# A change to a kernel

A Trainium2 kernel in raw Bass. Each change is traced through the code before it is run; then its result is given, and at the end why.

## The inputs

From the reference program:

~~~python
D_MODEL = 1024
BATCH = 1
SEQ = 512
DEPTH = 2
HEAD_DIM = 64
ATTN_HEADS = (D_MODEL // 2) // HEAD_DIM
ATTN_KV_HEADS = ATTN_HEADS // 4
WINDOW = 128
ATTN_BLOCK = 128
ROPE_THETA = 10000.0
CONV_CH = D_MODEL // 2
CONV_WIDTH = 3
Q_W = ATTN_HEADS * HEAD_DIM
KV_W = ATTN_KV_HEADS * HEAD_DIM
EVEN_IN_W = Q_W + 2 * KV_W + 3 * CONV_CH
EVEN_MIX_W = Q_W + CONV_CH
DN_HEAD_DIM = 128
DN_HEADS = D_MODEL // DN_HEAD_DIM
DN_W = DN_HEADS * DN_HEAD_DIM
DN_CONV_WIDTH = 4
DN_CHUNK = 64
ODD_IN_W = 4 * DN_W + 2 * DN_HEADS
D_FF = -(-8 * D_MODEL // (3 * 256)) * 256
EPS = 1e-6
N_EVEN = (DEPTH + 1) // 2
N_ODD = DEPTH // 2
kernel_name = 'hybrid_swa_shortconv_gdn_block'
_drawn_inputs = setup_inputs
def setup_inputs(seed: int = 0) -> dict:
    key = jax.random.key(seed)
    ks = jax.random.split(key, 20)
    nrm = lambda k_, shape, scale: jax.random.normal(k_, shape, jnp.float32) * scale
    dt = jnp.exp(jax.random.uniform(ks[12], (N_ODD, DN_HEADS), jnp.float32,
                                    np.log(1e-3), np.log(1e-1)))
    return {
        'x': nrm(ks[0], (BATCH, SEQ, D_MODEL), 1.0),
        'even_norm': 1.0 + nrm(ks[1], (N_EVEN, D_MODEL), 0.02),
        'even_w_in': nrm(ks[2], (N_EVEN, D_MODEL, EVEN_IN_W), D_MODEL ** -0.5),
        'even_q_gain': 1.0 + nrm(ks[3], (N_EVEN, HEAD_DIM), 0.02),
        'even_k_gain': 1.0 + nrm(ks[4], (N_EVEN, HEAD_DIM), 0.02),
        'even_sinks': nrm(ks[5], (N_EVEN, ATTN_HEADS), 0.5),
        'even_conv_w': nrm(ks[6], (N_EVEN, CONV_WIDTH, CONV_CH), CONV_WIDTH ** -0.5),
        'even_w_out': nrm(ks[7], (N_EVEN, EVEN_MIX_W, D_MODEL), EVEN_MIX_W ** -0.5),
        'odd_norm': 1.0 + nrm(ks[8], (N_ODD, D_MODEL), 0.02),
        'odd_w_in': nrm(ks[9], (N_ODD, D_MODEL, ODD_IN_W), D_MODEL ** -0.5),
        'odd_conv_w': nrm(ks[10], (N_ODD, DN_CONV_WIDTH, 3 * DN_W), DN_CONV_WIDTH ** -0.5),
        'odd_a_log': jnp.log(jax.random.uniform(ks[11], (N_ODD, DN_HEADS), jnp.float32, 1.0, 16.0)),
        'odd_dt_bias': dt + jnp.log(-jnp.expm1(-dt)),
        'odd_o_gain': 1.0 + nrm(ks[13], (N_ODD, DN_HEAD_DIM), 0.02),
        'odd_w_out': nrm(ks[14], (N_ODD, DN_W, D_MODEL), DN_W ** -0.5),
        'ffn_norm': 1.0 + nrm(ks[15], (DEPTH, D_MODEL), 0.02),
        'ffn_w_gate_up': nrm(ks[16], (DEPTH, D_MODEL, 2 * D_FF), D_MODEL ** -0.5),
        'ffn_w_down': nrm(ks[17], (DEPTH, D_FF, D_MODEL), D_FF ** -0.5),
    }
def setup_inputs(seed=0):
    import zlib
    import numpy as np
    out = dict(_drawn_inputs(seed))
    spreads = {}
    factors = {'even_q_gain': 8.0,
     'even_k_gain': 8.0,
     'even_sinks': 64.0,
     'odd_norm': 4.319,
     'odd_o_gain': 17.691,
     'ffn_norm': 2.963}
    for name, (base, spread) in spreads.items():
        noise = np.random.default_rng([zlib.crc32(name.encode()), seed]).standard_normal(out[name].shape)
        drawn = base * np.exp(spread * noise) if base else spread * noise
        out[name] = __import__('jax').numpy.asarray(drawn.astype(out[name].dtype))
    for name, factor in factors.items():
        out[name] = (out[name] * factor).astype(out[name].dtype)
    return out
~~~

## The kernel

This version passes the check below. Parts that the changes do not touch are left out, as marked.

~~~python
from contextlib import ExitStack
import numpy as np
import concourse.bass as bass
from concourse import mybir
F32 = mybir.dt.float32
F32R = mybir.dt.float32r
U32 = mybir.dt.uint32
ALU = mybir.AluOpType
ACT = mybir.ActivationFunctionType
AX = mybir.AxisListType
P = 128
# ... lines 12 to 36 stand in the diff
E_OUT0 = E_IN0 + 18
E_GU0 = E_OUT0 + 8
# ... lines 39 to 45 stand in the diff
C0_HALF, C0_ROT, C0_SUP = 3 * P, 4 * P, 5 * P
C0_COS = 6 * P
C0_SIN = C0_COS + T
C0_NEG = C0_SIN + T
# ... lines 50 to 63 left out
H_TAP, H_G, H_GC, H_BETA, H_NBETA, H_N = 0, 12, 16, 20, 24, 28
class Steps:
    def __init__(self, sem, names):
        self.sem = sem
# ... lines 68 to 74 stand in the diff
        def sem(name):
            return ctx.enter_context(nc.semaphore(name))
        x = sb("x", [P, KT, T])
        mov_hi = sb("mov_hi", [P, KT, T], F32R)
        mov_lo = sb("mov_lo", [P, KT, T], F32R)
        raw = sb("raw", [P, RING, SLOT])
        w_hi = sb("w_hi", [P, 2, SLOT], F32R)
        w_lo = sb("w_lo", [P, 2, SLOT], F32R)
# ... lines 83 to 112 left out
        mix = sb0("mix", [P, KT, T])
# ... lines 114 to 135 left out
        W = sb("W", [P, 2, 2, P])
# ... lines 137 to 139 left out
        R = sb("R", [P, 2, 2, P])
        V = sb("V", [P, 2, 2, P])
        Y = sb("Y", [P, 2, P])
# ... lines 143 to 149 left out
        HP = sb("HP", [P, DN_HEADS, H_N])
        ors = sb("ors", [P, T])
        osq, og = sq[:, 0, :], sq[:, 1, :]
        dno = sb("dno", [P, KT, T])
# ... lines 154 to 157 left out
        bank = [ctx.enter_context(nc.psum_tensor(f"bank{i}", [P, T], F32)) for i in range(8)]
        def c_(at, layer=0, n=P):
            return (cst0, cst1)[layer][:, at:at + n]
# ... lines 161 to 174 left out
        unit_loaded = [sem(f"unit_loaded{i}") for i in range(RING)]
        w_hi_ready = sem("w_hi_ready")
        w_lo_ready = sem("w_lo_ready")
# ... lines 178 to 183 stand in the diff
        norm_sum = sem("norm_sum")
        rstd_log = sem("rstd_log")
        rstd_ready = sem("rstd_ready")
# ... lines 187 to 234 left out
        sc_vec = Steps(sem("sc_vec"), "vn0 S0 r1 vn1 S1 r2 vn2 S2 r3 vn3 gain out")
        sc_act = Steps(sem("sc_act"), "sq log rs")
        block = ctx.enter_context(nc.Block())
        def step(eng, of, n, name):
            if not isinstance(n, int) or n >= 0:
                eng.wait_ge(of.sem, of.after(n, name))
        def many(eng, s, n):
            if not isinstance(n, int) or n > 0:
# ... lines 243 to 248 left out
        def _(sp):
            def load(unit0, rounds, src, kt):
                if not (isinstance(rounds, int) and unit0 + RING * rounds < RING):
                    sp.wait_ge(w_lo_ready, unit0 - RING + 1 + RING * rounds)
                slot = unit0 % RING
                sp.dma_start(raw[:, slot, 0:kt * UW], src).then_inc(unit_loaded[slot], 16)
            def phase(unit0, w, kt, rounds):
                with sp.Fori(0, rounds) as i:
                    for n in range(RING):
                        load(unit0 + n, i, w[4 * i + n], kt)
            for n in range(IN0_UNITS):
                load(U_IN0 + n, 0, w_in0[n], KT)
            phase(U_OUT0, w_out0, KT, 2)
# ... lines 262 to 268 stand in the diff
        def _(pe):
            def unit_ap(w, unit0):
                return w[:, unit0 % 2, :].rearrange("p (k n) -> p k n", n=UW)
            def hi_passes(dst, unit0, src_hi, src_lo, ks, first, each=None):
                w = unit_ap(w_hi, unit0)
                for n, k in enumerate(ks):
                    if each:
                        each(n)
                    pe.matmul(dst, w[:, k, :], src_hi[:, k, :], start=first and n == 0, stop=False)
                    pe.matmul(dst, w[:, k, :], src_lo[:, k, :], start=False, stop=False)
            def lo_passes(dst, unit0, src_hi, ks, last):
                w = unit_ap(w_lo, unit0)
                for n, k in enumerate(ks):
                    mm = pe.matmul(dst, w[:, k, :], src_hi[:, k, :], start=False,
                                   stop=last and n == len(ks) - 1)
                return mm
            def project(dst, unit0, rounds, ks=range(KT), src_hi=mov_hi, src_lo=mov_lo, first=True,
                        last=True, each=None):
                pe.wait_ge(w_hi_ready, unit0 + 1 + RING * rounds)
                hi_passes(dst, unit0, src_hi, src_lo, ks, first, each)
                pe.wait_ge(w_lo_ready, unit0 + 1 + RING * rounds)
                lo_passes(dst, unit0, src_hi, ks, last).then_inc(passes, 1)
            def filled(fill):
                return lambda n: pe.wait_ge(lo_ready, 8 * fill + n + 1)
# ... lines 293 to 304 left out
            def turn_v():
                pe.wait_ge(taken, E_IN0 + 6)
                pe.wait_ge(rstd_ready, 1)
                for b in range(NB):
                    mm = pe.transpose(bank[7][:, b * P:(b + 1) * P], vT[:, b * P:(b + 1) * P], ident[0])
                mm.then_inc(v_turned, 1)
            def scores(n):
# ... lines 312 to 316 left out
                for t in range(4):
# ... lines 318 to 321 left out
                    mm = pe.matmul(bank[5 + g][:, t * P:(t + 1) * P], q, qk[rows, 4, b * P:(b + 1) * P],
                                   start=True, stop=True)
                mm.then_inc(scored, 1)
            def turn_probs(n):
# ... lines 326 to 328 left out
                for t in range(4):
                    mm = pe.transpose(bank[7][:, t * P:(t + 1) * P], prob[:, n % 2, t, :], ident[0])
                mm.then_inc(turned, 1)
            def pv(n):
# ... lines 333 to 337 left out
                for t in range(4):
# ... lines 339 to 341 left out
                    mm = pe.matmul(y[rows, t * P:(t + 1) * P], vtok[:, b, rows],
                                   probT[:, n % 2, 1, t, :], start=b == 0, stop=True)
                mm.then_inc(pv_done, 1)
# ... lines 345 to 365 left out
            def out_project(u0, e0, fill, order):
                for m in range(KT):
                    pe.wait_ge(taken, e0 + max(m - 1, 0))
                    project(bank[m % 2][:], u0 + m, 0, ks=order, each=filled(fill) if m == 0 else None)
            out_project(U_OUT0, E_OUT0, 1, MIX_ORDER)
            def ffn(u_gu, e_gu, u_down, e_down, z, fill, blk0):
                def gate_up(unit0, rounds, e_at, first=False):
                    for t in range(4):
                        if not first:
                            pe.wait_ge(taken, e_at + t + 1)
# ... lines 376 to 379 left out
                pe.wait_ge(taken, e_gu)
# ... lines 381 to 383 left out
                pe.wait_ge(taken, e_down)
                pe.wait_ge(act_lo_ready, 2 * (blk0 + 11))
                with pe.Fori(0, 4) as i:
                    for m in range(2):
                        for half in range(2):
                            if half == 0:
                                pe.wait_ge(taken, e_down + m - 1 + 2 * i)
                            part = slice(half * FH, (half + 1) * FH)
                            project(bank[m][:], u_down + 2 * m + half, i, range(FH),
                                    act_hi[:, part, :], act_lo[:, part, :],
                                    first=half == 0, last=half == 1)
            ffn(U_GU0, E_GU0, U_DOWN0, E_DOWN0, 1, 2, 0)
            pe.wait_ge(taken, E_IN1)
            pe.wait_ge(prm_loaded, 16)
            for k in range(KT):
                pe.wait_ge(gt_x, k + 1)
                pe.matmul(bank[6][0:16, :], prm[:, R_BA + 16 * k:R_BA + 16 * (k + 1)],
                          (gam, gamL)[k % 2][:].rearrange("p c n -> p (c n)"), start=k == 0,
                          stop=k == KT - 1).then_inc(gt_x_used, 1)
# ... lines 403 to 405 left out
            for c in range(NB):
                mm = pe.transpose(bank[5][:, 16 * c:16 * (c + 1)], ba[:, c * P:(c + 1) * P],
                                  cst1[0:16, C_ID:C_ID + 16])
            mm.then_inc(gt_pe.sem, 1)
# ... lines 410 to 413 left out
            def project_quarter(n, j):
                tile, part = divmod(j, 4)
                dst = bank[tile % 2][:]
                if part == 0:
                    if not isinstance(n, int) or n or tile > 1:
                        pe.wait_ge(taken, E_IN1 - 1 + tile + 4 * n)
                    pe.wait_ge(w_hi_ready, U_IN1 + tile + 1 + 4 * n)
                if part < 3:
                    ks = (range(0, 3), range(3, 6), range(6, 8))[part]
                    hi_passes(dst, U_IN1 + tile, mov_hi, mov_lo, ks, first=part == 0,
                              each=(lambda _, k0=ks[0]: pe.wait_ge(lo_ready, 8 * 3 + k0 + len(ks)))
                              if isinstance(n, int) and n == 0 and tile == 0 else None)
                else:
                    pe.wait_ge(w_lo_ready, U_IN1 + tile + 1 + 4 * n)
                    lo_passes(dst, U_IN1 + tile, mov_hi, range(KT), last=True).then_inc(passes, 1)
# ... lines 429 to 434 left out
            def prep_rows(n, par):
                step(pe, pr_act, n, "lnk")
                for c in range(NB):
                    mm = pe.matmul(bank[4][:, c * P:(c + 1) * P],
                                   hp[:, par, H_G + c:H_G + c + 1].to_broadcast([P, P]), upper[1],
                                   start=True, stop=True)
                mm.then_inc(pr_pe.sem, 1)
            def prep_gram(n, par):
                step(pe, pr_vec, n, "kn")
                for c in range(NB):
                    kc = qkv[:, par, 1, c * P:(c + 1) * P]
                    mm = pe.matmul(bank[5][:, c * P:(c + 1) * P], kc, kc, start=True, stop=True)
                mm.then_inc(pr_pe.sem, 1)
            def prep_turn_a(n):
                step(pe, pr_vec, n, "A3")
                for c in range(NB):
                    mm = pe.transpose(bank[5][:, c * P:(c + 1) * P], nA[:, c, :], ident[1])
                mm.then_inc(pr_pe.sem, 1)
            def prep_qk(n, par):
                step(pe, pr_act, n, "eR")
                step(pe, pr_vec, n, "qn")
                for c in range(NB):
                    mm = pe.matmul(bank[4][:, c * P:(c + 1) * P], qkv[:, par, 1, c * P:(c + 1) * P],
                                   qkv[:, par, 0, c * P:(c + 1) * P], start=True, stop=True)
                mm.then_inc(pr_pe.sem, 1)
            def prep_turn_kv(n, par, part):
                step(pe, pr_vec, n, "WT" if part == 1 else "att")
                dst = bank[5] if part == 1 else bank[4]
                for c in range(NB):
                    mm = pe.transpose(dst[:, c * P:(c + 1) * P], qkv[:, par, part, c * P:(c + 1) * P],
                                      ident[1])
                mm.then_inc(pr_pe.sem, 1)
            def inv_y(n, par, lvl):
# ... lines 468 to 472 left out
                for q in range(2):
                    mm = pe.matmul(bank[2][:, q * P:(q + 1) * P], W[:, par, q, :], R[:, par, q, :],
                                   start=True, stop=True)
                mm.then_inc(iv_pe.sem, 1)
            def inv_z(n, par, lvl):
# ... lines 478 to 483 left out
                for q in range(2):
                    mm = pe.matmul(bank[2][:, (q + 2) * P:(q + 3) * P], V[:, par, q, :], Y[:, q, :],
                                   start=True, stop=True)
                mm.then_inc(iv_pe.sem, 1)
                for q in range(2):
                    mm = pe.matmul(bank[3][:, q * P:(q + 1) * P], Y[:, q, :], V[:, par, q, :],
                                   start=True, stop=True)
                mm.then_inc(iv_pe.sem, 1)
            def scan_k(n, par, c):
                step(pe, sc_vec, n, f"S{c - 1}")
                pe.matmul(bank[6][:, 0:P], kd[:, par, c * P:(c + 1) * P], S[:], start=True,
                          stop=True).then_inc(sc_pe.sem, 1)
            def scan_v(n, par, c):
# ... lines 497 to 500 left out
                else:
                    step(pe, sc_vec, n, f"r{c}")
# ... lines 503 to 505 left out
            def scan_o(n, par, c):
                if c == 0:
                    step(pe, sc_vec, n - 1, "gain")
                    step(pe, pr_pool, n, "qd")
                step(pe, sc_vec, n, f"vn{c}")
# ... lines 511 to 513 left out
                mm = pe.matmul(o, vn[:], attT[:, par, c, :], start=c == 0, stop=True)
                if c < NB - 1:
                    mm = pe.matmul(bank[6][:, 2 * P:3 * P], kdec[:, par, c, :], vn[:], start=True,
                                   stop=True)
                mm.then_inc(sc_pe.sem, 1)
# ... lines 519 to 524 stand in the diff
                    if proj:
# ... lines 526 to 531 stand in the diff
                        if j in INV_Y:
                            inv_y(n - 2, par, INV_Y.index(j) + 1)
                        if j in INV_Z:
                            inv_z(n - 2, par, INV_Z.index(j) + 1)
# ... lines 536 to 544 left out
                    if prep:
# ... lines 546 to 551 left out
                        if j == 12:
                            prep_qk(n - 1, other)
                        if j == 13:
                            prep_turn_kv(n - 1, other, 1)
# ... lines 556 to 562 stand in the diff
            def gain_col(z, m):
                return prm[:, bass.ds(R_GAIN + 8 * z + m, 1)]
            def lo_of_x(count, lo, hi, xm, gain):
                dve.wait_ge(hi_ready, count)
                dve.scalar_tensor_tensor(out=lo, in0=xm, scalar=gain, in1=hi.bitcast(F32),
                                         op0=ALU.mult, op1=ALU.subtract).then_inc(lo_ready, 1)
            def fill_from_x(fill, z):
                for m in range(KT):
                    lo_of_x(8 * fill + m + 1, mov_lo[:, m, :], mov_hi[:, m, :], x[:, m, :],
                            gain_col(z, m))
            def fill_from(fill, n, src, k):
                dve.wait_ge(hi_ready, 8 * fill + n + 1)
                dve.tensor_tensor(mov_lo[:, k, :], src[:, k, :], mov_hi[:, k, :].bitcast(F32),
                                  ALU.subtract).then_inc(lo_ready, 1)
            dve.wait_ge(prm_loaded, 16)
            fill_from_x(0, 0)
# ... lines 579 to 592 left out
            def head_rope(n):
# ... lines 594 to 599 left out
                dve.tensor_tensor(qk[:, n, :], rope_c[:, n % 2, :], rope_s[:],
                                  ALU.add).then_inc(hd_rope.sem, 1)
            def take_conv(n):
                grp, r = divmod(n - 6, 6)
                kind, t = divmod(r, 2)
                c = 2 * grp + t
                dve.wait_ge(passes, n + 1)
                src = bank[n % 2][:]
                if kind == 0:
                    dve.tensor_tensor(gate_c[:, t, :], src, rstd2[:], ALU.mult).then_inc(taken, 1)
                elif kind == 1:
                    step(dve, cc_vec, c - 2, "tap2")
                    dve.wait_ge(pad0, 2)
                    dve.wait_ge(taken, n - 1)
                    dve.tensor_tensor(cx[:, t, 2:T + 2], src, gate_c[:, t, :],
                                      ALU.mult).then_inc(taken, 1)
                else:
                    dve.wait_ge(cc_scale, c + 1)
                    dve.tensor_tensor(mix[:, 4 + c, :], src, conv0[:, t, :],
                                      ALU.mult).then_inc(taken, 1)
            def conv_taps(c):
                dve.wait_ge(cc_tap, c + 1)
                t = c % 2
                for j in (1, 2):
                    if j == 2:
                        step(dve, cc_vec, c, "tap1")
                    dve.scalar_tensor_tensor(out=conv0[:, t, :], in0=cx[:, t, j:j + T],
                                             scalar=prm[:, R_CONV0 + 3 * c + j:R_CONV0 + 3 * c + j + 1],
                                             in1=conv0[:, t, :], op0=ALU.mult,
                                             op1=ALU.add).then_inc(cc_vec.sem, 1)
            def softmax_max(n):
# ... lines 631 to 645 left out
                dve.tensor_tensor(sgap[:, r, :], prm[:, R_SINK + 4 * g:R_SINK + 4 * g + 4], nmx[:, r, :],
                                  ALU.add).then_inc(sm_max.sem, 1)
            def softmax_den(n):
                r = n % 2
                step(dve, sm_exp, n, "sink")
                dve.tensor_tensor(den2[:, r, :], den[:, r, :], esink[:, r, :],
                                  ALU.add).then_inc(sm_den.sem, 1)
# ... lines 653 to 661 left out
            for n in range(18):
                if 9 <= n <= 16:
                    softmax_den(n - 9)
                if n < 6:
                    dve.wait_ge(passes, n + 1)
                    dst = qk[:, n, :] if n < 5 else vT[:]
                    dve.tensor_tensor(dst, bank[n % 2][:], rstd[:], ALU.mult).then_inc(taken, 1)
# ... lines 669 to 682 left out
            def residual(xm, src, npass):
                dve.wait_ge(passes, npass)
                dve.tensor_tensor(xm, src, xm, ALU.add).then_inc(taken, 1)
            def out_project(u0, z, fill):
                for m in range(KT):
                    residual(x[:, m, :], bank[m % 2][:], u0 + m + 1)
                fill_from_x(fill, z)
            def ffn(u_gu, e_gu, u_down, e_down, z, blk0, nz, fill):
                def block_(u0, blk, at, e_at):
                    for t in range(2):
                        dve.wait_ge(passes, u0 + t + 1)
                        many(dve, gated, 2 * blk + t - 1)
                        dve.tensor_tensor(gs[:, t, :], bank[t][:], rstd[:], ALU.mult).then_inc(taken, 1)
                    for t in range(2):
                        dve.wait_ge(passes, u0 + 3 + t)
                        many(dve, act_lo_ready, 2 * blk + t - 1)
                        dve.tensor_tensor(us[:, t, :], bank[2 + t][:], rstd[:], ALU.mult).then_inc(taken, 1)
                        dve.wait_ge(silu_g, 2 * blk + t + 1)
                        dve.wait_ge(taken, e_at + 3 + t)
# ... lines 702 to 713 left out
                with dve.Fori(0, 4) as i:
                    for m in range(2):
                        at = bass.ds(2 * i + m, 1)
# ... lines 717 to 729 left out
            dve.wait_ge(passes, U_IN1)
            for k in range(KT):
                many(dve, gt_x_used, k - 1)
                dve.wait_ge(taken, E_IN1)
                dve.tensor_scalar((gam, gamL)[k % 2][:].rearrange("p c n -> p (c n)"), x[:, k, :],
                                  gain_col(2, k), None, ALU.mult).then_inc(gt_x, 1)
            for j in range(3):
                dve.memset(u[:, j, 0:3], 0.0).then_inc(zeroed, 1)
            dve.wait_ge(gt_x_used, KT)
# ... lines 739 to 769 left out
            def take(n, tile):
                dve.wait_ge(passes, U_IN1 + tile + 1 + 4 * n)
                src = bank[tile % 2][:]
                if tile < 3:
# ... lines 774 to 776 left out
                    dst = u[:, tile, 3:T + 3]
                else:
                    dst = dno[:, bass.ds(n, 1), :].rearrange("p a n -> p (a n)")
                dve.tensor_tensor(dst, src, rstd[:], ALU.mult).then_inc(taken, 1)
            def conv_tap(n, par, part, j):
# ... lines 782 to 785 left out
                dve.scalar_tensor_tensor(out=qkv[:, par, part, :], in0=u[:, part, j:j + T],
                                         scalar=hp[:, par, H_TAP + 4 * part + j:H_TAP + 4 * part + j + 1],
                                         in1=qkv[:, par, part, :], op0=ALU.mult,
                                         op1=ALU.add).then_inc(taps.sem, 1)
# ... lines 790 to 872 left out
            def scan(ins):
                ins.then_inc(sc_vec.sem, 1)
            def scan_r(n, par, c):
# ... lines 876 to 878 left out
                scan(dve.scalar_tensor_tensor(out=R1[:], in0=bank[6][:, 0:P],
                                              scalar=betab[:, par, c:c + 1], in1=bv[:, par, c, :],
                                              op0=ALU.mult, op1=ALU.add))
# ... lines 882 to 885 left out
            def scan_s(n, par, c):
# ... lines 887 to 889 left out
                else:
                    scan(dve.scalar_tensor_tensor(out=S[:], in0=S[:], scalar=decb[:, par, c:c + 1],
                                                  in1=bank[6][:, 2 * P:3 * P], op0=ALU.mult,
                                                  op1=ALU.add))
            def scan_gain(n):
                step(dve, sc_act, n, "sq")
                step(dve, silu, n + 1, "z")
                step(dve, sc_vec, n - 1, "out")
                z = dno[:, bass.ds(n, 1), :].rearrange("p a n -> p (a n)")
                scan(dve.scalar_tensor_tensor(out=og, in0=bank[7][:], scalar=prm[:, R_OG:R_OG + 1],
                                              in1=z, op0=ALU.mult, op1=ALU.mult))
            def scan_out(n):
                step(dve, sc_act, n, "rs")
                step(dve, sc_vec, n, "gain")
                z = dno[:, bass.ds(n, 1), :].rearrange("p a n -> p (a n)")
                scan(dve.tensor_tensor(z, og, ors[:], ALU.mult))
            def period(n, par, rounds, proj_, prep_, inv, scan_):
                other = 1 - par
                if proj_:
                    step(dve, taps, n - 2, "v3")
                    step(dve, pr_vec, n - 2, "beta")
# ... lines 911 to 916 stand in the diff
                        if j in INV_Z:
                            inv_x(n - 2, par, INV_Z.index(j) + 1)
                    if scan_:
# ... lines 920 to 946 left out
                    if proj_ and j % 4 == 3:
                        take(n, j // 4)
                    if proj_ and j in TAPS:
# ... lines 950 to 959 stand in the diff
            def exp_table():
                act.preload_act_table_set("natural_log_exp_and_others")
            def silu_table():
                act.preload_act_table_set("silu_and_others")
            act.dma_start(prm[:], params).then_inc(prm_loaded, 16)
            for j in range(4):
                act.dma_start(flat(x[:, 2 * j:2 * j + 2, :]), xT[:, 2 * T * j:2 * T * (j + 1)]
                              ).then_inc(x_loaded[j], 16)
            act.dma_start(kpt[:], kept).then_inc(kept_loaded, 16)
            act.dma_start(cst0[:], consts0).then_inc(cst_loaded, 16)
            exp_table()
            def split(unit0, rounds=0):
# ... lines 972 to 978 stand in the diff
                act.activation(hi, xm, ACT.Copy, scale=gain).then_inc(hi_ready, 1)
            def gain_col(z, m):
                return prm[:, bass.ds(R_GAIN + 8 * z + m, 1)]
            def fill_from(src, k):
                act.activation(mov_hi[:, k, :], src[:, k, :], ACT.Copy).then_inc(hi_ready, 1)
            def sq_free(z, m_abs):
                many(act, added.sem, 9 * z + m_abs)
            def square_x(m, xm):
                act.activation(sq[:, m % 2, :], xm, ACT.Square).then_inc(squared, 1)
            def rstd_of(z):
                act.wait_ge(norm_sum, z + 1)
                act.activation(rstd[:], bank[7][:], ACT.Ln, bias=eps_col,
                               scale=1.0 / D).then_inc(rstd_log, 1)
                act.wait_ge(rstd_log, z + 1)
                act.activation(rstd[:], rstd[:], ACT.Exp, scale=-0.5).then_inc(rstd_ready, 1)
            act.wait_ge(prm_loaded, 16)
            for m in range(KT):
                act.wait_ge(x_loaded[m // 2], 16)
                round_x(mov_hi[:, m, :], x[:, m, :], gain_col(0, m))
                if m == 0:
                    split(0)
            for m in range(KT):
                sq_free(0, m)
                square_x(m, x[:, m, :])
            split(1)
            act.wait_ge(kept_loaded, 16)
            rstd_of(0)
            def head_square(n):
                act.wait_ge(taken, n + 1)
# ... lines 1008 to 1016 left out
            def first_tap(c):
                n = 8 + c if c < 2 else 12 + c
                act.wait_ge(taken, n + 1)
                many(act, taken, 10 + c - 2 + 1 if c > 1 else 0)
# ... lines 1021 to 1034 left out
            for n in range(18):
                split(n + 2)
# ... lines 1037 to 1052 left out
            act.wait_ge(passes, U_OUT0)
            act.wait_ge(taken, E_OUT0)
            for k in MIX_ORDER[0:4]:
                fill_from(mix, k)
            act.wait_ge(pv_done, 8)
            act.activation(mix[:, 0:4, 3 * P:4 * P], chunks(bank[3][:]), ACT.Copy).then_inc(y_copied, 1)
# ... lines 1059 to 1073 stand in the diff
                        split(unit0 + t + 2, rounds)
                        act.wait_ge(taken, e_at + t + 1)
                        act.activation(gs[:, t, :], gs[:, t, :], ACT.Silu).then_inc(silu_g, 1)
                    for t in range(2):
                        split(unit0 + t + 4, rounds)
                        act.wait_ge(gated, 2 * blk + t + 1)
                        act.activation(at(t), us[:, t, :], ACT.Copy).then_inc(act_hi_ready, 1)
                def down_(unit0, rounds, at, e_at, m_at):
                    for m in range(2):
                        for half in range(2):
                            if unit0 + 2 * m + half + 2 < U_END:
                                split(unit0 + 2 * m + half + 2, rounds)
                        xm = x[:, at(m), :].rearrange("p a n -> p (a n)")
                        if nz is not None:
                            sq_free(nz, m_at + m)
                        act.wait_ge(taken, e_at + m + 1)
                        if nz is None:
                            act.dma_start(outT[at(m), :, :].rearrange("a p n -> p (a n)"),
                                          xm).then_inc(out_done, 16)
                        else:
                            round_x(mov_hi[:, at(m), :].rearrange("p a n -> p (a n)"), xm,
                                    gain_col(nz, m_at + m))
                            square_x(m, xm)
# ... lines 1097 to 1107 left out
                if nz is not None:
                    rstd_of(nz)
            out_project(U_OUT0, E_OUT0, 1)
            ffn(U_GU0, E_GU0, U_DOWN0, E_DOWN0, 0, 2)
            act.wait_ge(passes, U_IN1)
            act.dma_start(cst1[:], consts1).then_inc(cst_loaded, 16)
# ... lines 1114 to 1120 left out
            def first_tap1(n, par, part):
                act.wait_ge(fetched, n + 1)
                act.wait_ge(taken, E_IN1 + part + 1 + 4 * n)
# ... lines 1124 to 1152 left out
            def scan_norm(n):
                step(act, sc_pe, n, "sum")
                step(act, sc_vec, n - 1, "out")
# ... lines 1156 to 1159 left out
            def period(n, par, rounds, proj_, prep_, inv, scan_):
                other = 1 - par
                if prep_:
                    prep_norms(n - 1)
# ... lines 1164 to 1171 stand in the diff
                if proj_:
                    split(U_IN1 + 4, n)
                    first_tap1(n, par, 2)
                if scan_:
                    scan_square(n - 3)
                    scan_norm(n - 3)
                if proj_ or prep_:
                    silu_table()
                    if isinstance(n, int) and n == 0:
                        act.nop().then_inc(silu.sem, 1)
                    else:
                        act.wait_ge(taken, E_IN1 + 4 * n)
                        z = dno[:, bass.ds(n - 1, 1), :].rearrange("p a n -> p (a n)")
                        act.activation(z, z, ACT.Silu).then_inc(silu.sem, 1)
                    if proj_:
                        for part, name in enumerate("qkv"):
                            step(act, taps, n, name + "3")
                            act.activation(qkv[:, par, part, :], qkv[:, par, part, :],
                                           ACT.Silu).then_inc(silu.sem, 1)
                            if name == "k":
# ... lines 1192 to 1203 stand in the diff
        def _(pool):
            def add_squares(z):
                many(pool, norm_sum, z)
                pool.memset(sqsum[:], 0.0).then_inc(added.sem, 1)
            def add_square(z, m, m_abs):
                pool.wait_ge(squared, 8 * z + m_abs + 1)
                pool.wait_ge(added.sem, 9 * z + 1 + m_abs)
# ... lines 1211 to 1217 stand in the diff
            split(0)
            add_squares(0)
            for m in range(KT):
                add_square(0, m, m)
            split(1)
# ... lines 1223 to 1236 left out
            for n in range(18):
                split(n + 2)
# ... lines 1239 to 1244 left out
            def out_project(u0, z):
                add_squares(z)
                for m in range(KT):
                    split(u0 + m + 2)
                    add_square(z, m, m)
            def ffn(u_gu, u_down, nz):
                def down_(unit0, rounds, m_at):
                    for m in range(2):
                        for half in range(2):
                            if unit0 + 2 * m + half + 2 < U_END:
                                split(unit0 + 2 * m + half + 2, rounds)
                        if nz is not None:
                            add_square(nz, m, m_at + m)
                for t in range(4):
                    split(u_gu + t + 2)
                if nz is not None:
                    add_squares(nz)
                with pool.Fori(0, 9) as i:
                    for t in range(4):
                        split(u_gu + 4 + t + 2, i)
                for t in range(4):
                    split(u_gu + 40 + t + 2)
# ... lines 1267 to 1269 left out
            out_project(U_OUT0, 1)
# ... lines 1271 to 1279 left out
            def prep_mt(n, par):
# ... lines 1281 to 1284 left out
                prep(pool.tensor_tensor(MT[:, par], MT[:, par], over_chunks(ident[1], 2), ALU.add))
# ... lines 1286 to 1293 left out
            def period(n, par, rounds, proj_, prep_, inv, scan_):
                other = 1 - par
                if proj_:
                    split(U_IN1 + 2, n)
                if prep_:
# ... lines 1299 to 1304 stand in the diff
                    split(U_IN1 + 4, n)
                if prep_:
# ... lines 1307 to 1316 stand in the diff
INV_Z = (1, 4, 7, 9, 12, 15)
# ... lines 1318 to 1323 stand in the diff
    period(1, 1, 0, True, True, False, False)
    period(2, 0, 1, True, True, True, False)
    period(3, 1, 1, True, True, True, True)
# ... lines 1327 to 1332 left out
def constants():
    f = np.float32
    i = np.arange(P)
    kept = np.zeros((P, K_N), f)
    kept[:, K_ONES:K_ONES + P] = 1
    kept[:, K_EPS] = EPS
# ... lines 1339 to 1358 left out
    for lvl in range(1, 7):
# ... lines 1360 to 1362 left out
        at = P * (lvl - 1)
        c1[:, C1_OFF + at:C1_OFF + at + P] = row // s ^ 1 == col // s
        c1[:, C1_DIAG + at:C1_DIAG + at + P] = same & np.where(even, row >= col, row <= col)
    return kept, c0, c1
def units(w, kt):
    n = w.shape[1] // UW
    return np.ascontiguousarray(w.reshape(kt, P, n, UW).transpose(2, 1, 0, 3)).reshape(n, P, kt * UW)
def kernel(**inputs):
# ... lines 1371 to 1373 left out
    cols = lambda v: v.reshape(-1, P).T
    rows = lambda v: np.broadcast_to(v.reshape(1, -1), (P, v.size))
    heads = [h for t in range(4) for h in (t, t + 4)]
    w = a["even_w_in"][0]
    w_q = w[:, 0:512].reshape(D, 8, HEAD)[:, heads].reshape(D, 512)
    w_kv = w[:, 512:768]
    gate_b, gate_c, xin = w[:, 768:1280], w[:, 1280:1792], w[:, 1792:2304]
    w_in0 = np.concatenate([w_q, w_kv] + [m[:, 2 * P * g:2 * P * (g + 1)] for g in range(2)
# ... lines 1382 to 1388 stand in the diff
        return np.concatenate([g, u], 2).reshape(D, 2 * FF)
    def down(m):
        return np.ascontiguousarray(m.reshape(2, FH, P, KT, UW).transpose(3, 0, 2, 1, 4)
                                    ).reshape(DOWN_UNITS, P, FH * UW)
    params = np.concatenate([
# ... lines 1394 to 1396 left out
        a["even_conv_w"][0].reshape(3, 4, P).transpose(2, 1, 0).reshape(P, 12),
        rows(a["odd_a_log"][0]), rows(a["odd_dt_bias"][0]), a["odd_o_gain"][0][:, None],
        a["odd_conv_w"][0].reshape(4, 3, DN_HEADS, P).transpose(3, 2, 1, 0).reshape(P, 96),
        w1[:, 4 * D:].reshape(KT, P, 16).transpose(1, 0, 2).reshape(P, 128),
    ], 1)
    kept, consts0, consts1 = constants()
    arrays = {
        "xT": a["x"][0].T.reshape(KT, P, T).transpose(1, 0, 2).reshape(P, KT * T),
        "params": params,
# ... lines 1406 to 1412 stand in the diff
    aps = []
    for name, v in arrays.items():
        arrays[name] = np.ascontiguousarray(v)
        aps.append(nc.dram_tensor(name, v.shape, F32, kind="ExternalInput").ap())
    outT = nc.dram_tensor("outT", (KT, P, T), F32, kind="ExternalOutput").ap()
    trunk(nc, *aps, outT)
    r = run(nc, [arrays], core_ids=[0])
    return np.ascontiguousarray(r.results[0]["outT"].reshape(D, T).T).reshape(1, T, D)
~~~

## The check

Each version is built for the chip and then run in the instruction-level simulator with its race detector on. The run must end, and the outputs must be finite and agree with the reference within bounds. A version can fail by a data race, a semaphore race, a deadlock, NaN or inf, wrong values, a read of memory that it has not written, or a refusal by the build. The simulator fills memory that was never written with NaN and refuses most reads of bytes that still belong to an earlier tile.

## Change 1, to the kernel above

~~~diff
--- before.py
+++ after.py
@@ -12,25 +12,28 @@
 T = 512
 D = 1024
 KT = D // P
+DN_HEADS = 8
 HEAD = 64
 NB = T // P
 FF = 2816
 FT = FF // P
 FH = FT // 2
 UW = P
-DN_HEADS = 8
 EPS = 1e-6
 RING = 4
 SLOT = FH * UW
 NEG = -1e30
-IN0_UNITS, OUT_UNITS, GU_UNITS, DOWN_UNITS, IN1_UNITS = 18, 8, 44, 16, 32
+IN0_UNITS, OUT_UNITS, GU_UNITS, DOWN_UNITS, IN1_UNITS, LATE_UNITS = 18, 8, 44, 16, 32, 4
+EARLY = 5
+LATE = DN_HEADS - EARLY
 U_IN0 = 0
 U_OUT0 = U_IN0 + IN0_UNITS
 U_GU0 = U_OUT0 + OUT_UNITS
 U_DOWN0 = U_GU0 + GU_UNITS
 U_IN1 = U_DOWN0 + DOWN_UNITS
 U_OUT1 = U_IN1 + IN1_UNITS
-U_GU1 = U_OUT1 + OUT_UNITS
+U_LATE = U_OUT1 + OUT_UNITS
+U_GU1 = U_LATE + LATE_UNITS
 U_DOWN1 = U_GU1 + GU_UNITS
 U_END = U_DOWN1 + DOWN_UNITS
 E_IN0 = 0
@@ -39,7 +42,8 @@
 E_DOWN0 = E_GU0 + 44
 E_IN1 = E_DOWN0 + 8
 E_OUT1 = E_IN1 + 32
-E_GU1 = E_OUT1 + 8
+E_LATE = E_OUT1 + 8
+E_GU1 = E_LATE + 8
 E_DOWN1 = E_GU1 + 44
 K_ONES, K_EPS, K_N = 0, P, P + 1
 C_ID, C_UP, C_LOW = 0, P, 2 * P
@@ -68,7 +72,7 @@
         self.names = names.split()
     def after(self, n, step):
         return n * len(self.names) + self.names.index(step) + 1
-def trunk(nc, xT, params, kept, consts0, consts1, w_in0, w_out0, w_gu0, w_down0, w_in1, w_out1, w_gu1, w_down1, outT):
+def trunk(nc, xT, params, kept, consts0, consts1, w_in0, w_out0, w_gu0, w_down0, w_in1, w_early1, w_late1, w_gu1, w_down1, outT):
     with ExitStack() as ctx:
         def sb(name, shape, dt=F32):
             return ctx.enter_context(nc.sbuf_tensor(name, shape, dt))
@@ -178,6 +182,7 @@
         hi_ready = sem("hi_ready")
         lo_ready = sem("lo_ready")
         passes = sem("passes")
+        late_half = sem("late_half")
         taken = sem("taken")
         squared = sem("squared")
         added = Steps(sem("added"), "zero t0 t1 t2 t3 t4 t5 t6 t7")
@@ -262,7 +267,8 @@
             phase(U_GU0, w_gu0, KT, 11)
             phase(U_DOWN0, w_down0, FH, 4)
             phase(U_IN1, w_in1, KT, 8)
-            phase(U_OUT1, w_out1, KT, 2)
+            phase(U_OUT1, w_early1, EARLY, 2)
+            phase(U_LATE, w_late1, 2 * LATE, 1)
             phase(U_GU1, w_gu1, KT, 11)
             phase(U_DOWN1, w_down1, FH, 4)
         @block.tensor
@@ -519,6 +525,40 @@
             def scan_sum(n):
                 step(pe, sc_act, n, "sq")
                 pe.matmul(bank[6][:], ones, osq, start=True, stop=True).then_inc(sc_pe.sem, 1)
+            def early_piece(m, piece):
+                hi_ks, lo_ks = EARLY_PIECES[piece]
+                dst = bank[m % 2][:]
+                if piece == 0:
+                    if m == 0:
+                        pe.wait_ge(lo_ready, 8 * 4 + EARLY)
+                    pe.wait_ge(taken, E_OUT1 + max(m - 1, 0))
+                    pe.wait_ge(w_hi_ready, U_OUT1 + m + 1)
+                if hi_ks:
+                    hi_passes(dst, U_OUT1 + m, mov_hi, mov_lo, hi_ks, first=piece == 0)
+                if lo_ks:
+                    pe.wait_ge(w_lo_ready, U_OUT1 + m + 1)
+                    last = lo_ks[-1] == EARLY - 1
+                    mm = lo_passes(dst, U_OUT1 + m, mov_hi, lo_ks, last)
+                    if last:
+                        mm.then_inc(passes, 1)
+            def late_project():
+                for b in range(LATE_UNITS):
+                    unit = U_LATE + b
+                    pe.wait_ge(w_hi_ready, unit + 1)
+                    for t in range(2):
+                        wh, wl = (unit_ap(w, unit)[:, LATE * t:LATE * (t + 1)] for w in (w_hi, w_lo))
+                        pe.wait_ge(taken, E_LATE + 2 * b + t - 1)
+                        for k in range(LATE):
+                            if unit == U_LATE and t == 0:
+                                pe.wait_ge(lo_ready, 8 * 4 + EARLY + k + 1)
+                            pe.matmul(bank[t][:], wh[:, k, :], mov_hi[:, EARLY + k, :], start=k == 0, stop=False)
+                            pe.matmul(bank[t][:], wh[:, k, :], mov_lo[:, EARLY + k, :], start=False, stop=False)
+                        if t == 0:
+                            pe.wait_ge(w_lo_ready, unit + 1)
+                        for k in range(LATE):
+                            mm = pe.matmul(bank[t][:], wl[:, k, :], mov_hi[:, EARLY + k, :], start=False,
+                                           stop=k == LATE - 1)
+                        mm.then_inc((late_half, passes)[t], 1)
             def period(n, par, rounds, proj, prep, inv, scan):
                 other = 1 - par
                 for j in range(16):
@@ -526,6 +566,9 @@
                         project_quarter(n, j)
                         if isinstance(n, int) and n == 0 and j == 5:
                             gate_cumsum()
+                    else:
+                        for m, piece in EARLY_STEPS.get((n, j), ()):
+                            early_piece(m, piece)
                     if prep and j == 0:
                         prep_sums(n - 1)
                     if inv:
@@ -556,7 +599,7 @@
                         if j == 14:
                             prep_turn_kv(n - 1, other, 2)
             all_periods(pe, period)
-            out_project(U_OUT1, E_OUT1, 4, range(KT))
+            late_project()
             ffn(U_GU1, E_GU1, U_DOWN1, E_DOWN1, 3, 5, 11)
         @block.vector
         def _(dve):
@@ -911,6 +954,11 @@
                     dve.tensor_copy(hp[:, par, :], HP[:, bass.ds(n, 1), :].rearrange("p a n -> p (a n)")
                                     ).then_inc(fetched, 1)
                 for j in range(16):
+                    if not proj_ and (n, j) in EARLY_TAKEN:
+                        m = EARLY_TAKEN[n, j]
+                        residual(x[:, m, :], bank[m % 2][:], U_OUT1 + m + 1)
+                    if not proj_ and n == DN_HEADS and 1 <= j <= EARLY:
+                        fill_from(4, j - 1, dno, j - 1)
                     if inv:
                         if j in INV_Y:
                             inv_y(n - 2, par, INV_Y.index(j) + 1)
@@ -950,10 +998,19 @@
                         conv_tap(n, par, *TAPS[j])
                 if scan_:
                     scan_out(n - 3)
-                for k in {8: range(6), 9: (6,), 10: (7,)}.get(n if isinstance(n, int) else 0, ()):
-                    fill_from(4, k, dno, k)
+                if not proj_:
+                    if n == 10:
+                        residual(x[:, 7, :], bank[1][:], U_OUT1 + 8)
+                    fill_from(4, n - 3, dno, n - 3)
             all_periods(dve, period)
-            out_project(U_OUT1, 3, 5)
+            for m in range(KT):
+                b, t = divmod(m, 2)
+                if t == 0:
+                    dve.wait_ge(late_half, b + 1)
+                    dve.tensor_tensor(x[:, m, :], bank[t][:], x[:, m, :], ALU.add).then_inc(taken, 1)
+                else:
+                    residual(x[:, m, :], bank[t][:], U_LATE + b + 1)
+            fill_from_x(5, 3)
             ffn(U_GU1, E_GU1, U_DOWN1, E_DOWN1, 3, 11, None, None)
         @block.scalar
         def _(act):
@@ -972,7 +1029,7 @@
                 act.wait_ge(unit_loaded[unit0 % RING], 16 * (unit0 // RING + 1) + 16 * rounds)
                 if not (isinstance(rounds, int) and unit0 + RING * rounds < 2):
                     act.wait_ge(passes, unit0 - 1 + RING * rounds)
-                n = unit_tiles(unit0) * UW
+                n = unit_tiles(unit0 + RING * rounds if isinstance(rounds, int) else unit0) * UW
                 act.activation(w_hi[:, unit0 % 2, 0:n], raw[:, unit0 % RING, 0:n],
                                ACT.Copy).then_inc(w_hi_ready, 1)
             def round_x(hi, xm, gain):
@@ -1059,15 +1116,17 @@
             act.wait_ge(y_copied, 4)
             for k in MIX_ORDER[4:8]:
                 fill_from(mix, k)
+            def next_input(z):
+                for m in range(KT):
+                    round_x(mov_hi[:, m, :], x[:, m, :], gain_col(z, m))
+                rstd_of(z)
             def out_project(u0, e0, z):
                 for m in range(KT):
                     split(u0 + m + 2)
                     act.wait_ge(taken, e0 + m + 1)
                     sq_free(z, m)
                     square_x(m, x[:, m, :])
-                for m in range(KT):
-                    round_x(mov_hi[:, m, :], x[:, m, :], gain_col(z, m))
-                rstd_of(z)
+                next_input(z)
             def ffn(u_gu, e_gu, u_down, e_down, blk0, nz):
                 def block_(unit0, rounds, blk, at, e_at):
                     for t in range(2):
@@ -1164,8 +1223,16 @@
                 if proj_:
                     split(U_IN1 + 2, n)
                     first_tap1(n, par, 0)
+                if not proj_ and n == DN_HEADS:
+                    act.wait_ge(passes, U_OUT1)
+                    for k in range(EARLY):
+                        step(act, sc_vec, k, "out")
+                        fill_from(dno, k)
                 if prep_:
                     prep_decays(n - 1)
+                if not proj_:
+                    for m in EARLY_SPLITS[n][0]:
+                        split(U_OUT1 + m + 2)
                 if proj_:
                     split(U_IN1 + 3, n)
                     first_tap1(n, par, 1)
@@ -1192,12 +1259,19 @@
                                 prep_squares(n, par)
                         split(U_IN1 + 5, n)
                     exp_table()
-                for k in {8: range(6), 9: (6,), 10: (7,)}.get(n if isinstance(n, int) else 0, ()):
-                    act.wait_ge(passes, U_OUT1)
-                    step(act, sc_vec, k, "out")
-                    fill_from(dno, k)
+                if not proj_:
+                    step(act, sc_vec, n - 3, "out")
+                    fill_from(dno, n - 3)
+                    for m in EARLY_SPLITS[n][1]:
+                        split(U_OUT1 + m + 2)
             all_periods(act, period)
-            out_project(U_OUT1, E_OUT1, 3)
+            for m in range(KT):
+                if m % 2 == 0:
+                    split(U_LATE + m // 2 + 2)
+                act.wait_ge(taken, E_LATE + m + 1)
+                sq_free(3, m)
+                square_x(m, x[:, m, :])
+            next_input(3)
             ffn(U_GU1, E_GU1, U_DOWN1, E_DOWN1, 11, None)
             act.wait_ge(out_done, 16 * KT)
         @block.gpsimd
@@ -1211,7 +1285,7 @@
                 pool.tensor_tensor(sqsum[:], sqsum[:], sq[:, m % 2, :], ALU.add).then_inc(added.sem, 1)
             def split(unit0, rounds=0):
                 pool.wait_ge(w_hi_ready, unit0 + 1 + RING * rounds)
-                n = unit_tiles(unit0) * UW
+                n = unit_tiles(unit0 + RING * rounds if isinstance(rounds, int) else unit0) * UW
                 pool.tensor_tensor(w_lo[:, unit0 % 2, 0:n], raw[:, unit0 % RING, 0:n],
                                    w_hi[:, unit0 % 2, 0:n].bitcast(F32),
                                    ALU.subtract).then_inc(w_lo_ready, 1)
@@ -1299,6 +1373,9 @@
                     prep_masks(n - 1)
                 if proj_:
                     split(U_IN1 + 3, n)
+                else:
+                    for m in EARLY_SPLITS[n][0]:
+                        split(U_OUT1 + m + 2)
                 if prep_:
                     prep_mt(n - 1, other)
                 if proj_:
@@ -1307,10 +1384,19 @@
                     prep_decayed(n - 1, other)
                 if proj_:
                     split(U_IN1 + 5, n)
+                else:
+                    for m in EARLY_SPLITS[n][1]:
+                        split(U_OUT1 + m + 2)
             all_periods(pool, period)
-            out_project(U_OUT1, 3)
+            add_squares(3)
+            for m in range(KT):
+                if m % 2 == 0:
+                    split(U_LATE + m // 2 + 2)
+                add_square(3, m, m)
             ffn(U_GU1, U_DOWN1, None)
 def unit_tiles(unit):
+    if U_OUT1 <= unit < U_GU1:
+        return EARLY if unit < U_LATE else 2 * LATE
     return FH if U_DOWN0 <= unit < U_IN1 or U_DOWN1 <= unit else KT
 MIX_ORDER = [4, 5, 6, 7, 0, 1, 2, 3]
 INV_Y = (0, 2, 5, 8, 10, 13)
@@ -1318,6 +1404,12 @@
 SCAN_V = (0, 4, 7, 10)
 SCAN_O = (1, 5, 8, 11)
 SCAN_K = (3, 6, 9)
+EARLY_PIECES = ((range(0, 2), ()), (range(2, 4), ()), (range(4, 5), range(0, 2)), ((), range(2, 5)))
+EARLY_AT = ([(8, j) for j in range(4, 16)] + [(9, j) for j in range(4, 12)]
+            + [(10, j) for j in (1, 3, 4, 5, 6, 7, 8, 9, 11, 14, 14, 15)])
+EARLY_STEPS = {at: [divmod(n, 4) for n, a in enumerate(EARLY_AT) if a == at] for at in EARLY_AT}
+EARLY_TAKEN = {(8, 8): 0, (8, 12): 1, (9, 0): 2, (9, 8): 3, (9, 12): 4, (10, 6): 5, (10, 11): 6}
+EARLY_SPLITS = {8: ((0,), (1,)), 9: ((2, 3, 4), ()), 10: ((5, 6), (7,))}
 TAPS = {5: (0, 1), 6: (0, 2), 7: (0, 3), 8: (1, 1), 9: (1, 2), 10: (1, 3), 12: (2, 1), 13: (2, 2), 14: (2, 3)}
 def all_periods(eng, period):
     period(0, 0, 0, True, False, False, False)
@@ -1382,7 +1474,7 @@
                                           for m in (gate_c, xin, gate_b)], 1)
     wo = a["even_w_out"][0]
     w_out0 = np.concatenate([wo[0:512].reshape(8, HEAD, D)[heads].reshape(512, D), wo[512:]], 0)
-    w1 = a["odd_w_in"][0]
+    w1, w_out1 = a["odd_w_in"][0], a["odd_w_out"][0]
     w_in1 = w1[:, 0:4 * D].reshape(D, 4, DN_HEADS, P).transpose(0, 2, 1, 3).reshape(D, 4 * D)
     def gate_up(m):
         g, u = (h.reshape(D, -1, 1, 2 * P) for h in (m[:, :FF], m[:, FF:]))
@@ -1406,7 +1498,9 @@
         "kept": kept, "consts0": consts0, "consts1": consts1,
         "w_in0": units(w_in0, KT), "w_out0": units(w_out0, KT),
         "w_gu0": units(gate_up(a["ffn_w_gate_up"][0]), KT), "w_down0": down(a["ffn_w_down"][0]),
-        "w_in1": units(w_in1, KT), "w_out1": units(a["odd_w_out"][0], KT),
+        "w_in1": units(w_in1, KT), "w_early1": units(w_out1[:EARLY * P], EARLY),
+        "w_late1": units(w_out1[EARLY * P:], LATE).reshape(LATE_UNITS, 2, P, -1).transpose(0, 2, 1, 3
+                                                                          ).reshape(LATE_UNITS, P, -1),
         "w_gu1": units(gate_up(a["ffn_w_gate_up"][1]), KT), "w_down1": down(a["ffn_w_down"][1]),
     }
     nc = bacc.Bacc("TRN2", target_bir_lowering=False, num_devices=1)
~~~

### Trace

1. Hunks in the diff's order.
 - Constants: `EARLY = 5`, `LATE = 3`, `LATE_UNITS = 4`. This gives U_OUT1=118, U_LATE=126, U_GU1=130, U_DOWN1=174, U_END=190, and E_OUT1=110, E_LATE=118, E_GU1=126, E_DOWN1=170.
 - Signature: `w_out1` becomes `w_early1`, `w_late1`. A semaphore `late_half` is added.
 - Load queue: eight units of 5 tiles, then four units of 6 tiles, into `raw`.
 - PE: `early_piece` (banks 0/1, `mov_hi`, `mov_lo`, `passes`), `late_project` (banks 0/1, `late_half`, `passes`), and calls inside `period`.
 - DVE: residuals by `EARLY_TAKEN`, `fill_from(4, j - 1, ...)` at period 8 for j=1..5, one fill at the end of each late period, and the late residuals.
 - ACT: `split` size by unit, fills 0..4 early in period 8, `EARLY_SPLITS`, the late splits and squares, `next_input`.
 - Pool: the same split sizes and schedule, and the late squares.
 - Tables: `unit_tiles`, `EARLY_PIECES`, `EARLY_AT`, `EARLY_STEPS`, `EARLY_TAKEN`, `EARLY_SPLITS`.
 - Host: `w_out1` rows are cut at 640 into `units(..., 5)` and pairs of `units(..., 3)`.

2. Do the totals of the counting semaphores meet? `passes`: the last piece of each early m adds one, 118 to 126; `late_project` adds one per unit at t=1, 126 to 130 = U_GU1. `taken`: seven entries of `EARLY_TAKEN` plus the residual at n=10 take 110 to 118; eight late adds take it to 126 = E_GU1. `lo_ready` in fill 4: five plus `fill_from(4, n - 3, ...)` for n=8, 9, 10 makes eight. ACT gives the same eight `hi_ready`. The totals agree.

3. Do the weight layouts and sizes fit? A late unit holds 6 x 128 = 768 columns, below SLOT = 11 x 128 = 1408. The host reshape puts tile pair (b, t) in order t, then k, and `unit_ap(w, unit)[:, LATE * t:LATE * (t + 1)]` picks that half. An early unit is 640 wide. For constant rounds `unit_tiles(unit0 + RING * rounds)` gives 8 for period 0 of IN1, since 86+5 lies below 118. For a split at U_IN1+4 or +5 with constant n=7, the unit is 118 or 119 and the size is EARLY, as loaded. With a loop register the base unit gives KT. The exact constant periods at the tail are partly left out; nothing printed contradicts this.

4. Are the splits complete? U_IN1+4 and +5 at n=7 supply units 118 and 119. `EARLY_SPLITS` for m=0..7 supplies 120..127. The late loop with m=0, 2, 4, 6 supplies 128..131. That matches the two-unit lead that `ffn` expects, where `split(u_gu + t + 2)` begins at 132.

5. Are banks 0 and 1 free when early pieces write? Piece 0 of m=0 waits `taken` 110, so every IN1 tile has been removed. Piece 0 of m=2 at (8,12) waits 111, which DVE gives at (8,8). Piece 0 of m=3 at (9,4) waits 112, from (8,12). Each wait names a DVE step at an earlier place, so overwrite order is held.

6. Are `mov_hi` and `mov_lo` safe to overwrite in period 8? ACT does `act.wait_ge(passes, U_OUT1)` first, and `passes` 118 comes from the last `lo_passes` of period 7. DVE writes `mov_lo` only after `hi_ready`, so it inherits that order. `step(act, sc_vec, 4, "out")` asks for 4*12+12=60, which `scan_out(4)` gives at the end of period 7. This closes.

7. Can PE pass its first early wait in period 8? `EARLY_AT` starts at (8, 4), so at j=4 PE calls `early_piece(0, 0)`. Its first line of work is `pe.wait_ge(lo_ready, 8 * 4 + EARLY)`, that is 37. Fills 0 to 3 leave 32, so all five new DVE fills are needed. The DVE line is `if not proj_ and n == DN_HEADS and 1 <= j <= EARLY: fill_from(4, j - 1, dno, j - 1)`: j=1 gives 33, j=2 gives 34, j=3 gives 35, j=4 gives 36, j=5 gives 37. The 37th increment therefore stands in DVE's iteration j=5.

8. What must DVE finish before its j=5? In each iteration the fill comes first, then `if inv:` with `inv_y` and `inv_x`. `INV_Z = (1, 4, 7, 9, 12, 15)` contains 4, so at j=4 DVE runs `inv_x(6, par, 2)`. Period 8 does the inverse of head n-2 = 6, which has to be there, as heads run 0..7 and the inverse follows projection by two periods.

9. Where is the matching PE work? In PE's period the `else:` branch with `early_piece` precedes `if inv:`. At j=4 `inv_z(6, par, 2)` is therefore issued after the wait for 37. `inv_z` writes bank 2 columns 256..511 and bank 3 for level 2. DVE's `inv_x` has its body left out. Can it be working one level behind? The call passes `INV_Z.index(j)+1`, with level 1 at j=1 and level 6 at j=15, the same six places as PE's six `inv_z`. If it took the previous level, level 6 would have no consumer and level 1 nothing to consume. It takes the products of `inv_z` of that level, so it must wait for them.

10. The cycle by hand: PE at (8,4) holds at `lo_ready` >= 37, with at most 36 present. DVE has done the fill for k=3 at j=4 and holds in `inv_x` level 2 for `iv_pe` increments from PE's `inv_z` level 2. Those instructions sit behind PE's wait, and the `lo_ready` increment sits behind DVE's `inv_x`. Each engine has its own instruction stream and program counter, by the Trainium skill's architecture page, and these semaphore waits stand in those streams, so neither can skip ahead.

11. Could another engine raise `lo_ready`? Only DVE's `lo_of_x` and `fill_from` among the printed lines do, besides left-out activation code that counts with `act_lo_ready`. Nothing else supplies the missing one. Could PE have issued `inv_z` level 2 sooner? Level 1 is at j=1, `inv_y` level 2 at j=2, and j=3 holds no inverse step. The cycle stands.

12. Later places, briefly: late t=0 waits `taken` E_LATE+2b-1, which frees bank 0, and t=1 waits E_LATE+2b, which follows the previous bank-1 take. `next_input(3)` rounds x after all squares. These are not reached.

13. Weighing: the counts, layouts and bank reuse agree, but the wait for 37 at PE j=4 depends on DVE j=5, which depends on PE j=4 through the level-2 inverse. The stall does not depend on timing. The forecast is that period 8 stops for ever. The only reservation is the unseen body of `inv_x`.

Verdict before the run: it deadlocks (chance of passing: 6 in 100).

### Result

The version deadlocked.

~~~text
DeadlockException: Deadlock detected!
simulate(): machine quiescent with 9 timeline(s) still parked — deadlock:
  Core 0: DVE waits for PE, PE waits for DVE.
  The program has branches, so an instruction said to be still to come may never run.
  Core 0: DVE is stuck at I-5868 (TensorTensor, kernel.py:900): iv_pe (Sem166) is 112 and must be >= 113. PE I-3291 (Matmult, kernel.py:491) would add 1, but comes 7 instructions after I-3283, where PE is stuck; 31 more instructions would add to it.
  Core 0: PE is stuck at I-3283 (EventSemaphore, just before kernel.py:283): lo_ready (Sem114) is 36 and must be >= 37. DVE I-5886 (TensorTensor, kernel.py:618) would add 1, but comes 11 instructions after I-5868, where DVE is stuck; 11 more instructions would add to it.
  Core 0: SP is stuck at I-8299 (FusedRegOps, just before kernel.py:259): w_lo_ready (Sem112) is 120 and must be >= 121. PL I-8129 (TensorTensor, kernel.py:1289) would add 1, but comes 3 instructions after I-8124, where PL is stuck; 29 more instructions would add to it.
  Core 0: ACT is stuck at I-7350 (EventSemaphore, just before kernel.py:1205): pr_vec (Sem163) is 149 and must be >= 153. DVE I-5881 (TensorScalarPtr, kernel.py:846) would add 1, but comes 7 instructions after I-5868, where DVE is stuck; 18 more instructions would add to it.
  Core 0: PL is stuck at I-8124 (EventSemaphor
~~~

## Trying a fix

Step 10 found this cycle. The message confirms it: PE waits for `lo_ready` 37 with 36 present, and DVE waits for `iv_pe` 113 with 112 present. Each missing increment stands behind the other engine's wait. The fifth fill must precede DVE's `inv_x` at j=4.

~~~diff
--- before.py
+++ after.py
@@ -958,6 +958,7 @@
                         m = EARLY_TAKEN[n, j]
                         residual(x[:, m, :], bank[m % 2][:], U_OUT1 + m + 1)
-                    if not proj_ and n == DN_HEADS and 1 <= j <= EARLY:
-                        fill_from(4, j - 1, dno, j - 1)
+                    if not proj_ and n == DN_HEADS and 1 <= j <= 4:
+                        for k in range(j - 1, EARLY if j == 4 else j):
+                            fill_from(4, k, dno, k)
                     if inv:
                         if j in INV_Y:
~~~

DVE now issues fills 3 and 4 at j=4 before its inverse, so `lo_ready` reaches 37 with PE no further than j=4. The fill needs `hi_ready` 37, which ACT gives before its stalled wait on `pr_vec`. The fill total stays eight. Later pieces, splits and takes appear ordered, but left-out waits in periods 8 to 10 and the unreached late projection could hide a second fault. The patch is likely to pass. Chance of passing: 86 in 100.

The patched version passed the check.

The run confirms that the cycle is gone and shows no second fault; no chip ran the patched version. The patch cures the fault and takes back no part of the change. "The fifth fill must precede DVE's `inv_x`" is false: a wait per piece (34, 36, 37) in `early_piece`, where piece 0 reads tiles 0 and 1, would likely do too.

## Why change 1 failed

The deciding rule comes from the code: an engine stops at its wait, so an increment that the other engine needs before it can release that wait has to stand ahead of the wait in the stream of the engine that gives it. Before the change, PE waited for fill 4 in `out_project`, after `all_periods`, so the inverse's `inv_z` never stood behind it. The Trainium skill's hang page lists unsatisfiable semaphore waits as a cause of hangs, so a chip would likely hang too (not run).

The trace in hindsight. The forecast was right, and steps 7 to 10 decided it. Steps 9 and 10 rested on the left-out body of `inv_x`, where the wait was inferred from the matching six places. The message settles that doubt: DVE lacks the first increment of level 2's `inv_z`, a count that the trace did not make. Step 3 left the tail's exact periods open. The trace named no second fault, and the patched version showed none.

To carry over. When work is slotted into numbered steps of two in-order engine streams, compare, for each new wait, the slot of the increment with the slot of the wait, and check whether an existing wait between them needs, directly or through a third engine, work that now stands behind the new wait; equal totals do not show this.
